# A change to a kernel

A Trainium2 kernel in raw Bass. Each change is traced through the code before it is run; then its result is given, and at the end why.

## The inputs

From the reference program:

~~~python
D_MODEL = 1024
BATCH = 1
SEQ = 256
DEPTH = 2
DEC_BATCH = 8
DEC_SEQ = 8
PAST_LEN = 2048
PAGE_SIZE = 128
PLE_DIM = 256
W_POOL = 512
POOL_WINDOWS = (2, 4, 8, 16)
N_POOL_GROUPS = 4
POOL_GROUP = W_POOL // N_POOL_GROUPS
POOL_BUF = max(POOL_WINDOWS) - 1
W_SCONV = 512
SCONV_K = 3
W_CCONV = 512
CCONV_K = 31
D_FF = 2816
N_BRANCH = 3
IN_COLS = W_POOL + 3 * W_SCONV + 2 * W_CCONV + N_BRANCH * D_MODEL
EPS = 1e-6
kernel_name = "hybrid_pool_shortconv_conformer_decoder_step"
~~~

The reference program's inputs, by name, type and shape:

~~~text
x_prompt: float32 [1, 256, 1024]
x_sample: float32 [8, 8, 1024]
p_prompt: float32 [2, 1, 256, 256]
p_sample: float32 [2, 8, 8, 256]
state_pool: float32 [2, 8, 15, 512]
state_sconv: float32 [2, 8, 2, 512]
state_cconv: float32 [2, 8, 30, 512]
g_f1_pre: float32 [2, 1024]
w_f1_gate: float32 [2, 1024, 2816]
w_f1_up: float32 [2, 1024, 2816]
w_f1_down: float32 [2, 2816, 1024]
g_f1_post: float32 [2, 1024]
g_mix_pre: float32 [2, 1024]
w_in: float32 [2, 1024, 6144]
pool_w: float32 [2, 4, 128, 128]
pool_scale: float32 [2, 512]
w_pool_out: float32 [2, 512, 1024]
sc_conv: float32 [2, 3, 512]
w_sc_out: float32 [2, 512, 1024]
cf_conv: float32 [2, 31, 512]
cf_conv_b: float32 [2, 512]
cf_ln_g: float32 [2, 512]
cf_ln_b: float32 [2, 512]
w_cf_out: float32 [2, 512, 1024]
w_o: float32 [2, 1024, 1024]
g_mix_post: float32 [2, 1024]
g_f2_pre: float32 [2, 1024]
w_f2_gate: float32 [2, 1024, 2816]
w_f2_up: float32 [2, 1024, 2816]
w_f2_down: float32 [2, 2816, 1024]
g_f2_post: float32 [2, 1024]
g_ple_pre: float32 [2, 1024]
w_ple_gate: float32 [2, 1024, 1024]
w_ple_proj: float32 [2, 256, 1024]
g_ple_post: float32 [2, 1024]
g_final: float32 [1024]
~~~

## The kernel

This version passes the check below. Parts that the changes do not touch are left out, as marked.

~~~python
from contextlib import ExitStack
import concourse.bass as bass
from concourse import mybir
F32 = mybir.dt.float32
F32R = mybir.dt.float32r
ALU = mybir.AluOpType
ACT = mybir.ActivationFunctionType
P = 128
DEPTH = 2
D = 1024
DFF = 2816
W = 512
PLE = 256
SEQ, NSEQ, SLEN = 256, 8, 8
T = SEQ + NSEQ * SLEN
TPAD = 384
DT, FT, WT, PT = D // P, DFF // P, W // P, PLE // P
EPS = 1e-6
CK, SK, WMAX = 31, 3, 16
CH, SH, AH = CK - 1, SK - 1, WMAX - 1
def padded(h):
    return h + SEQ + NSEQ * (h + SLEN)
PHASES = [("f1_up", FT // 2, DT), ("f1_dn", DT // 2, FT // 2),
# ... lines 24 to 28 left out
PAIRS = {n: p for n, p, _ in PHASES}
HALF = {n: t * P for n, _, t in PHASES}
# ... lines 31 to 33 left out
HMAX = max(HALF.values())
# ... lines 35 to 46 left out
NX = 5 * DT
# ... lines 48 to 52 left out
TAPS = [(k, t) for k in range(CK) for t in (0, 1)]
# ... lines 54 to 58 left out
_COLS = [("g_f1_post", DT), ("g_mix_pre", DT), ("g_mix_post", DT), ("g_f2_pre", DT), ("g_f2_post", DT),
         ("g_ple_pre", DT), ("g_ple_post", DT), ("g_next", DT), ("pool_scale", WT), ("cf_conv_b", WT),
         ("cf_ln_g", WT), ("cf_ln_b", WT), ("sc_conv", SK * WT), ("cf_conv", CK * WT)]
COL = {n: sum(k for _, k in _COLS[:i]) for i, (n, _) in enumerate(_COLS)}
NCOL = sum(k for _, k in _COLS)
FIRST_G = DEPTH * NCOL
COUNTS = FIRST_G + DT
NPAR = COUNTS + WT * AH
HISTORY = [WT * NSEQ * k for k in (CH, SH, AH)]
STATES = [WT * (NSEQ + 1) * k for k in (CH, SH, AH)]
def trunk(nc, x, par, side, early, w_proj, streams, y, states):
    with ExitStack() as ctx:
        def sb(name, cols, dt=F32, where=ctx):
            return where.enter_context(nc.sbuf_tensor(name, [P, *cols], dt))
        def sem(name):
            return ctx.enter_context(nc.semaphore(name))
        raw = sb("raw", [4, HMAX])
        w_hi_sb = sb("w_hi_sb", [4, HMAX], F32R)
        w_lo_sb = sb("w_lo_sb", [4, HMAX], F32R)
        h = sb("h", [DT, T])
        x_hi = sb("x_hi", [DT, T], F32R)
        x_lo = sb("x_lo", [DT, T], F32R)
# ... lines 81 to 84 left out
        sq = sb("sq", [2, T])
        ssq = sb("ssq", [TPAD])
        rb = sb("rb", [T])
        pars = sb("pars", [NPAR])
        cur = sb("cur", [NCOL])
        ones = sb("ones", [P])
# ... lines 91 to 93 left out
        root = sb("root", [3])
# ... lines 95 to 107 left out
        bg = sb("bg", [WT, T])
        cc = sb("cc", [WT, T])
# ... lines 110 to 115 left out
        gate = sb("gate", [DT, T])
        ps = ctx.enter_context(nc.psum_tensor("ps", [P, 8, 512], F32))
        STATB = 7
        bc = ps[:, STATB, 64:64 + T]
        FIRST_BANKS = (4, 5, 6, 3)
        PROJ = DT * PT * P
        proj_raw = gate[:, :, :].rearrange("p k t -> p (k t)")[:, 0:PROJ]
        proj_hi = x_hi[:, :, :].rearrange("p k t -> p (k t)")[:, 0:PROJ]
        proj_lo = x_lo[:, :, :].rearrange("p k t -> p (k t)")[:, 0:PROJ]
# ... lines 125 to 132 stand in the diff
        const_ready = sem("const_ready")
        w_hi = sem("w_hi")
        w_lo = sem("w_lo")
        halves_done = sem("halves_done")
        moved = sem("moved")
        squared = sem("squared")
        f_out = sem("f_out")
        summed = sem("summed")
        stat_full = sem("stat_full")
        root_ready = sem("root_ready")
        rinv_ready = sem("rinv_ready")
        bc_full = sem("bc_full")
        rb_ready = sem("rb_ready")
        par_ready = sem("par_ready")
        step_t = sem("step_t")
        h_ready = sem("h_ready")
# ... lines 149 to 157 left out
        x_ready = sem("x_ready")
# ... lines 159 to 188 left out
        stored = sem("stored")
        y_ready = sem("y_ready")
        tick = sem("tick")
        block = ctx.enter_context(nc.Block())
        def v_half(L, ph, pair, j):
            return L * NHALF + 4 * (PAIR0[ph] + pair) + j + 1
        def v_moved(L, ph, n):
            return L * NMOVED + MOVED0[ph] + n + 5
        def v_sq(L, name, m):
            return L * NSQ + (m + 1 if name is None else DT + SQ0[name] + m + 1)
        def v_f(L, n, m):
            return (L * 4 + n) * DT + m + 3
        def v_stat(L, name):
            return L * NSTAT + (1 if name is None else STAT[name] + 2)
# ... lines 203 to 214 left out
        def pad_prompt(t, hist_rows, at):
            return t[:, at:at + SEQ]
        def pad_sample(t, hist_rows, at, n=SLEN):
            return t[:, hist_rows + SEQ:].rearrange("p (s w) -> p s w", w=hist_rows + SLEN)[:, :, at:at + n]
        def part(i, buf, hist_rows, tile, at):
            row = buf[:, tile, :]
            return pad_sample(row, hist_rows, at) if i else pad_prompt(row, hist_rows, at)
        def tok(i, row):
# ... lines 223 to 246 stand in the diff
                sp.dma_start(hist[:, 0:PT * T + WT * P], early[bass.ds(L, 1), :, :].rearrange("a p n -> (a p) n")).then_inc(early_in, 16)
                for ph, n, _ in PHASES:
                    if ph == "f1_dn":
                        sp.wait_ge(pw_split, L * 2 + 4)
                        sp.dma_start(hist[:, 0:sum(HISTORY)],
                                     side[bass.ds(L, 1), :, :].rearrange("a p n -> (a p) n")).then_inc(side_in, 16)
                    if ph == "f2_dn":
                        sp.wait_ge(moved, v_moved(L, "out2", DT - 1))
                        sp.dma_start(proj_raw, w_proj[bass.ds(L, 1), :, :].rearrange("a p n -> (a p) n")).then_inc(proj_in, 16)
                    if n > 2:
                        with sp.Fori(1 if ph == "f1_up" else 0, n) as i:
                            load_pair(L, ph, i)
# ... lines 259 to 265 stand in the diff
            def products(out, w, n, rhs_hi, rhs_lo, start, stop):
                whi, wlo = w_hi_sb[:, w, n:n + P], w_lo_sb[:, w, n:n + P]
                pe.matmul(out, whi, rhs_hi, start=start, stop=False, skip_group_check=True)
                pe.matmul(out, whi, rhs_lo, start=False, stop=False, skip_group_check=True)
                return pe.matmul(out, wlo, rhs_hi, start=False, stop=stop, skip_group_check=True)
            def wait_half(L, ph, pair, j):
                pe.wait_ge(w_lo, v_half(L, ph, pair, j) + 4)
            def pair_of_x(L, ph, pair, moved0, between={}, stat=None, banks_free=False, xl=None):
                for j in range(4):
# ... lines 275 to 279 left out
                    for k in range(DT):
                        if xl is not None and j == 0:
                            pe.wait_ge(x_ready, xl + k + 1)
                        mm = products(ps[:, j, 0:T], j, k * P, x_hi[:, k, :], x_lo[:, k, :], k == 0, k == DT - 1)
                    mm.then_inc(halves_done, 1)
                    if j in between:
                        between[j](L, stat)
            def first_pair(L, ph, xl, stat):
                half = DT // 2
                def some(j, ks):
                    for k in ks:
                        mm = products(ps[:, FIRST_BANKS[j], 0:T], j, k * P, x_hi[:, k, :], x_lo[:, k, :], k == 0, k == DT - 1)
                    return mm
                for j in range(3):
                    wait_half(L, ph, 0, j)
                for k in range(half):
                    pe.wait_ge(x_ready, xl + k + 1)
                    for j in range(3):
                        some(j, [k])
                wait_half(L, ph, 0, 3)
                if ph == "pg":
                    pe.wait_ge(proj_act, (L + 1) * (DT - PROJ_DVE))
                some(3, range(half))
                for k in range(half, DT):
                    pe.wait_ge(x_ready, xl + k + 1)
                    for j in range(2):
                        mm = some(j, [k])
                        if k == DT - 1:
                            mm.then_inc(halves_done, 1)
                some(2, range(half, DT)).then_inc(halves_done, 1)
                some(3, [half])
                sums(L, stat)
                some(3, range(half + 1, DT - 1))
                spread(L, stat)
                some(3, [DT - 1]).then_inc(halves_done, 1)
# ... lines 315 to 317 left out
            def sums(L, name):
                n = WT if name == "ln" else DT
                pe.wait_ge(summed, v_sq(L, name, n - 1))
                for t in range(3):
                    mm = pe.matmul(ps[:, STATB, t:t + 1], ssq[:, t * P:(t + 1) * P], ones[:, 0:1], start=True, stop=True)
                mm.then_inc(stat_full, 1)
            def spread(L, name):
                pe.wait_ge(rinv_ready, v_stat(L, name))
                for t in range(3):
                    n = min(P, T - t * P)
                    mm = pe.matmul(ps[:, STATB, 64 + t * P:64 + t * P + n], rinv[:, t:t + 1].broadcast_to([P, P]),
                                   ident[:, 0:n], start=True, stop=True)
                mm.then_inc(bc_full, 1)
            def down(L, ph, banks_left, which, n):
                with pe.Fori(0, PAIRS[ph]) as i:
                    pe.wait_ge(moved, banks_left)
                    for j in range(4):
                        g, c = j % 2, j // 2
                        wait_half(L, ph, i, j)
                        if c == 0:
                            pe.wait_ge(f_out, v_f(L, n, 2 * i + g - 2))
                        pe.wait_ge(mid_ready, L * 2 * FT + which * FT + 2 + (c + 1) * (FT // 2))
                        for k in range(FT // 2):
                            m = c * (FT // 2) + k
                            mm = products(ps[:, g, 0:T], j, k * P, mid_hi[:, m, :], mid_lo[:, m, :], m == 0, m == FT - 1)
                        mm.then_inc(halves_done, 1)
            def narrow(L, ph, kt, rhs_hi, rhs_lo):
                for j in range(4):
                    wait_half(L, ph, 0, j)
                    for c in range(2):
                        q = 2 * j + c
                        pe.wait_ge(moved, v_moved(L, ph, q) - 4)
                        for k in range(kt):
# ... lines 351 to 359 stand in the diff
                down(L, "f1_dn", v_moved(L, "f1_up", 4 * PAIRS["f1_up"] - 3), 0, 0)
                keep_warm(WARM_SUM)
                sums(L, "post1")
                spread(L, "post1")
                keep_warm(WARM_X)
                first_pair(L, "glu", v_x(L, "b1", -1), "pre1")
                pair_of_x(L, "glu", 1, v_moved(L, "glu", 4), banks_free=True)
                for ph in ("short", "pool", "bgate", "gate0"):
                    for i in range(PAIRS[ph]):
# ... lines 369 to 394 left out
                for j in range(4):
                    wait_half(L, "wo", 1, j)
                    pe.wait_ge(f_out, v_f(L, 1, j))
                    for k in range(DT):
                        mm = products(ps[:, j, 0:T], j, k * P, x_hi[:, k, :], x_lo[:, k, :], k == 0, k == DT - 1)
# ... lines 400 to 409 left out
                def project(q):
                    if q == 5:
                        pe.wait_ge(f_out, v_f(L, 2, DT - 1))
                    if q == DT - 1:
                        pe.wait_ge(proj_act, L * (DT - PROJ_DVE) + 1)
                    for k in range(PT):
# ... lines 416 to 420 left out
                        mm = pe.matmul(out, proj_lo[:, c:c + P], ph, start=False, stop=k == PT - 1)
                    mm.then_inc(proj_done, 1)
# ... lines 423 to 425 left out
                sums(L, "post3")
                project(2)
                spread(L, "post3")
                for q in range(3, DT):
                    project(q)
                pe.wait_ge(proj_dve, L * PROJ_DVE + PROJ_DVE)
                first_pair(L, "pg", v_x(L, "b3", -1), "pre3")
                pair_of_x(L, "pg", 1, v_moved(L, "pg", 4), banks_free=True)
                keep_warm(2 * WARM_SUM)
# ... lines 435 to 441 stand in the diff
            def split(L, ph, pair, j):
                if j % 2 == 0:
                    act.wait_ge(raw_in[j // 2], (L * NPAIR + PAIR0[ph] + pair + 1) * 16)
                act.wait_ge(halves_done, v_half(L, ph, pair, j))
                n = HALF[ph]
                act.activation(w_hi_sb[:, j, 0:n], raw[:, j, 0:n], ACT.Copy).then_inc(w_hi, 1)
            def square(src, L, name, m, par):
                act.wait_ge(summed, v_sq(L, name, m - 2))
                act.activation(sq[:, par, :], src, ACT.Square).then_inc(squared, 1)
            def finish_root(L, name):
                act.wait_ge(stat_full, v_stat(L, name))
# ... lines 453 to 459 stand in the diff
            def output(src, L, name, m, par, gain):
                square(src, L, name, m, par)
                act.activation(f[:, bass.ds(m, 1), :] if not isinstance(m, int) else f[:, m, :], src, ACT.Copy,
                               scale=cur[:, bass.ds(COL[gain] + m, 1)] if not isinstance(m, int)
                               else cur[:, COL[gain] + m:COL[gain] + m + 1]).then_inc(f_out, 1)
            def last_output(src, L, name, m, par, gain, nxt):
                square(src, L, name, m, par)
                if name == "post4":
                    act.preload_act_table(ACT.Sqrt)
# ... lines 469 to 475 stand in the diff
            def keep_product(L, q):
                act.wait_ge(proj_done, L * DT + q + 1)
                act.activation(gate[:, q, :], ps[:, PROJ_BANKS[q], 0:T], ACT.Copy).then_inc(proj_act, 1)
            def chase(L, n, pre, gain):
                if n == 2:
                    keep_product(L, 3)
                    keep_product(L, 4)
                for m in range(1, DT + 1):
                    if m < DT:
                        act.wait_ge(h_ready, L * 4 * DT + n * DT + m + 1)
                        if n == 2:
                            act.wait_ge(proj_done, x_over_proj(L, m))
                        act.activation(x_hi[:, m, :], h[:, m, :], ACT.Copy,
                                       scale=cur[:, COL[gain] + m:COL[gain] + m + 1]).then_inc(xhi_ready, 1)
                    else:
                        act.wait_ge(h_ready, L * 4 * DT + n * DT + m)
                    if m > len(CHASE_SQ):
                        act.wait_ge(summed, v_sq(L, pre, m - 1 - len(CHASE_SQ)))
                    act.activation(CHASE_SQ[(m - 1) % len(CHASE_SQ)], h[:, m - 1, :], ACT.Square).then_inc(squared, 1)
                    if n == 2 and m + 4 < DT:
                        keep_product(L, m + 4)
# ... lines 497 to 537 left out
            tap_of_3 = iter(range(1, CK))
            def product3(L):
# ... lines 540 to 545 left out
                if k > RING3:
                    act.wait_ge(tap3, L * (CK - 1) + k - RING3)
                c = COL["cf_conv"] + k * WT + 3
                for i in range(2):
                    op = act.activation(tok(i, sg[:, k % RING3, :]), part(i, cbuf, CH, 3, k), ACT.Copy, scale=cur[:, c:c + 1])
                op.then_inc(prod3, 1)
            def gates(L, ph, group, name, m0, nxt, pair):
                for j in range(4):
                    split(L, nxt, pair, j)
                    sigmoid(gate[:, m0 + j, :], ga[:, j % 2, :], L, group, j)
# ... lines 556 to 574 stand in the diff
                chase(L, 0, "pre1", "g_mix_pre")
                keep_norm(L, "pre1", "glu")
                for pair in range(2):
                    nxt = [("glu", 1), ("short", 0)][pair]
                    for j in range(4):
                        if pair or j >= 2:
                            split(L, nxt[0], nxt[1], j)
                        if j % 2 == 1:
                            act.wait_ge(moved, v_moved(L, "glu", 4 * pair + j))
                            act.activation(sg[:, j // 2, :], gb[:, j // 2, :], ACT.Sigmoid).then_inc(sig, 1)
                for nxt in (("short", 1), ("pool", 0), ("bgate", 0), ("gate0", 0)):
# ... lines 586 to 600 left out
                for j in range(4):
                    split(L, "out1", 0, j)
                    sigmoid(gate[:, 4 + j, :], ga[:, j % 2, :], L, *(("gate1", 4 + j) if j < 2 else ("gate1b", j - 2)))
                    if j == 1:
                        for g in range(WT):
                            act.wait_ge(poolw_done, L * WT + g + 1)
                            act.activation(y0_hi[:, g, :], ps[:, POOLW_BANKS[g], 0:T], ACT.Copy,
                                           scale=cur[:, COL["pool_scale"] + g:COL["pool_scale"] + g + 1]).then_inc(ya_hi, 1)
# ... lines 609 to 621 left out
                for t in range(WT):
                    act.wait_ge(ln_step, L * 3 * WT + WT + t + 1)
                    act.activation(sg[:, t, :], cc[:, t, :], ACT.Sigmoid,
                                   scale=cur[:, COL["cf_ln_g"] + t:COL["cf_ln_g"] + t + 1],
                                   bias=cur[:, COL["cf_ln_b"] + t:COL["cf_ln_b"] + t + 1]).then_inc(ln_sig, 1)
# ... lines 627 to 641 left out
                for pair, nxt in ((0, ("wo", 1)), (1, ("f2_up", 0))):
                    for j in range(4):
                        act.wait_ge(halves_done, v_half(L, "wo", pair, j) + 4)
# ... lines 645 to 652 left out
                act.dma_start(states[bass.ds(L, 1), :, :].rearrange("a p n -> (a p) n"), hist[:, :]).then_inc(stored, 16)
                ffn(L, "f2_up", "f2_dn", "pg", "post3", "g_f2_post")
                chase(L, 2, "pre3", "g_ple_pre")
                keep_norm(L, "pre3", "pg")
                for m in range(DT):
                    pair, j = divmod(m, 4)
                    if pair == 0 and j >= 2:
                        split(L, "pg", 1, j)
                    if m >= 4:
                        act.wait_ge(ple_out, L * DT + m - 3)
                    sigmoid(sg[:, m % RING3, :], ga[:, m % 2, :], L, "pg", m)
# ... lines 664 to 677 stand in the diff
            act.wait_ge(stored, 16 * (DEPTH + 1 + 4))
        @block.vector
        def _(dve):
            def split(L, ph, pair, j):
                dve.wait_ge(w_hi, v_half(L, ph, pair, j))
                n = HALF[ph]
                dve.tensor_tensor(w_lo_sb[:, j, 0:n], raw[:, j, 0:n], w_hi_sb[:, j, 0:n].bitcast(F32),
                                  ALU.subtract).then_inc(w_lo, 1)
            def add_square(L, name, m, par, src=None):
                dve.wait_ge(squared, v_sq(L, name, m))
                first = isinstance(m, int) and m == 0
                src = sq[:, par, :] if src is None else src
                if first:
                    dve.tensor_copy(ssq[:, 0:T], src).then_inc(summed, 1)
                else:
                    dve.wait_ge(summed, v_sq(L, name, m - 1))
                    dve.tensor_tensor(ssq[:, 0:T], ssq[:, 0:T], src, ALU.add).then_inc(summed, 1)
            def invert(L, name):
                dve.wait_ge(root_ready, v_stat(L, name))
                dve.reciprocal(rinv[:, :], root[:, :]).then_inc(rinv_ready, 1)
# ... lines 698 to 701 left out
            def boundary(L, n, b, post, pre, gain, nxt):
                g = COL[gain]
                def step(i):
                    if i >= len(STEP):
                        dve.wait_ge(h_ready, L * 4 * DT + n * DT + i - len(STEP) + 1)
                    if i == DT - 1:
                        dve.wait_ge(f_out, v_f(L, n, i))
                    dve.tensor_tensor(STEP[i % len(STEP)], f[:, i, :], bc, ALU.mult).then_inc(step_t, 1)
                def x_low(m):
                    if m == 0:
                        dve.wait_ge(x0_hi, L * 4 + n + 1)
                    else:
                        dve.wait_ge(xhi_ready, v_xhi(L, b, m))
                    dve.scalar_tensor_tensor(x_lo[:, m, :], h[:, m, :], cur[:, g + m:g + m + 1],
                                             x_hi[:, m, :].bitcast(F32), ALU.mult, ALU.subtract).then_inc(x_ready, 1)
                if n == 2:
                    keep_product(L, 0)
                    keep_product(L, 1)
                invert(L, post)
                if n == 2:
                    keep_product(L, 2)
                dve.wait_ge(bc_full, v_stat(L, post))
                dve.wait_ge(f_out, v_f(L, n, DT - 2))
                step(0)
                dve.wait_ge(step_t, L * 4 * DT + n * DT + 1)
                dve.tensor_tensor(h[:, 0, :], h[:, 0, :], STEP[0], ALU.add).then_inc(h_ready, 1)
                step(1)
                dve.wait_ge(h_ready, L * 4 * DT + n * DT + 1)
                if n == 2:
                    dve.wait_ge(proj_done, x_over_proj(L, 0))
                dve.tensor_scalar(x_hi[:, 0, :], h[:, 0, :], cur[:, g:g + 1], None, ALU.mult).then_inc(x0_hi, 1)
                x_low(0)
                step(2)
                for i in range(2, DT + 1):
                    if i + 1 < DT:
                        step(i + 1)
                    x_low(i - 1)
                    if i == 4:
                        if n == 3:
                            dve.wait_ge(w_lo, v_half(L + 1, "f1_up", 0, 2) + 4)
                        split(*nxt, 3)
                    if 3 <= i < 3 + EARLY_ADDS:
                        add_square(L, pre, i - 3, None, CHASE_SQ[i - 3])
                for m in range(EARLY_ADDS, DT):
                    add_square(L, pre, m, None, CHASE_SQ[m % len(CHASE_SQ)])
# ... lines 747 to 794 left out
            todo = iter(TAPS)
            def long_taps(L, n):
                for _ in range(n):
# ... lines 798 to 801 left out
                    for i in range(2):
                        src, dst = part(i, cbuf, CH, t, k), tok(i, cc[:, t, :])
# ... lines 804 to 806 left out
                        else:
                            dve.wait_ge(tap, L * NTAP + 2 * TAP_AT[k - 1, t] + i + 1)
                            dve.scalar_tensor_tensor(dst, src, cur[:, c:c + 1], dst, ALU.mult, ALU.add).then_inc(tap, 1)
            NC3 = (2 * SK + 1) * WT
            def short_conv(L, t):
                dve.wait_ge(cv_ready, L * WT + t + 1)
                for k in range(SK):
                    c = COL["sc_conv"] + k * WT + t
                    for i in range(2):
                        src, dst = part(i, sbuf, SH, t, k), tok(i, f[:, t, :])
                        if k == 0:
                            dve.tensor_scalar(dst, src, cur[:, c:c + 1], None, ALU.mult).then_inc(c3, 1)
                        else:
                            dve.wait_ge(c3, L * NC3 + 2 * SK * t + 2 * (k - 1) + i + 1)
                            dve.scalar_tensor_tensor(dst, src, cur[:, c:c + 1], dst, ALU.mult, ALU.add).then_inc(c3, 1)
            def short_gate(L, t):
                dve.wait_ge(c3, L * NC3 + 2 * SK * (t + 1))
                dve.wait_ge(moved, v_moved(L, "bgate", t))
                dve.tensor_tensor(f[:, t, :], f[:, t, :], bg[:, t, :], ALU.mult).then_inc(c3, 1)
            dve.memset(ssq[:, T:TPAD], 0.0).then_inc(w_lo, 4)
            dve.memset(ones[:, :], 1.0).then_inc(moved, 4)
            dve.memset(meanw[:, :], 1.0 / W).then_inc(const_ready, 1)
# ... lines 829 to 845 stand in the diff
                keep_norm(L, 0, None, "f1_up")
                ffn(L, "f1_up", "f1_dn", "glu", 0, "post1")
                boundary(L, 0, "b1", "post1", "pre1", "g_mix_pre", (L, "glu", 0))
                keep_norm(L, 1, "pre1", "glu")
                for n, (ph, pair, nxt) in enumerate([("glu", 0, ("glu", 1)), ("glu", 1, ("short", 0)),
                                                     ("short", 0, ("short", 1)), ("short", 1, ("pool", 0))]):
                    for j in range(4):
                        dve.wait_ge(halves_done, v_half(L, ph, pair, j) + 4)
# ... lines 854 to 861 left out
                for j in range(4):
                    dve.wait_ge(halves_done, v_half(L, "pool", 0, j) + 4)
                    dve.tensor_tensor(part(0, abuf, AH, j, AH), prompt(ps[:, j, 0:T]), prompt(rb), ALU.mult)
                    dve.tensor_tensor(part(1, abuf, AH, j, AH), sample(ps[:, j, 0:T]), sample(rb), ALU.mult).then_inc(moved, 1)
# ... lines 866 to 959 left out
                def embed(m):
                    dve.wait_ge(sig, v_sig(L, "pg", m))
                    dve.tensor_tensor(gate[:, m, :], gate[:, m, :], sg[:, m % RING3, :], ALU.mult).then_inc(ple_out, 1)
                for m in range(DT):
                    pair, j = divmod(m, 4)
                    dve.wait_ge(halves_done, v_half(L, "pg", pair, j) + 4)
                    if m >= 2:
                        dve.wait_ge(sig, v_sig(L, "pg", m - 2))
                    move(ga[:, m % 2, :], (FIRST_BANKS if pair == 0 else range(4))[j])
                    if m >= 1:
                        embed(m - 1)
                    if m >= 2:
                        add_square(L, "post4", m - 2, m % 2)
                    if pair == 0 and j >= 2:
                        split(L, "pg", 1, j)
# ... lines 975 to 986 stand in the diff
                pool.wait_ge(s, value)
                pool.sem_inc(tick, 1)
            def update_h(L, n):
                for m in range(1, DT):
                    pool.wait_ge(step_t, L * 4 * DT + n * DT + m + 1)
                    pool.tensor_tensor(h[:, m, :], h[:, m, :], STEP[m % len(STEP)], ALU.add).then_inc(h_ready, 1)
            def hidden(L, ph, which, pair):
                for g in range(2):
# ... lines 995 to 997 left out
                    pool.tensor_tensor(gb[:, g, :], ga[:, g, :], gb[:, g, :], ALU.mult).then_inc(swi, 1)
                    pool.wait_ge(swi, n + 1)
                    pool.wait_ge(sig, v_sig(L, "f1" if which == 0 else "f2", m))
                    pool.tensor_tensor(gb[:, g, :], gb[:, g, :], sg[:, g, :], ALU.mult).then_inc(swi, 1)
# ... lines 1002 to 1005 left out
                    pool.tensor_tensor(lo, gb[:, g:g + 1, :], hi.bitcast(F32), ALU.subtract).then_inc(mid_ready, 1)
            NPS = sum(g + 1 + 3 + 1 + 1 for g in range(WT))
            steps = [sum(k + 1 + 5 for k in range(g)) for g in range(WT)]
            tap_of_3 = iter(range(1, CK))
# ... lines 1010 to 1018 left out
            def pooling(L, g):
                n = L * NPS + steps[g]
                w, wide = 2 << g, padded(AH)
                src, s = abuf[:, g, :], 0
                pool.wait_ge(moved, v_moved(L, "pool", g))
                for k in range(g + 1):
# ... lines 1025 to 1031 left out
                    src = dst
# ... lines 1033 to 1036 left out
                pool.tensor_scalar(src[:, AH:wide], src[:, AH:wide], 1.0 / w, None, ALU.mult).then_inc(pstep, 1)
# ... lines 1038 to 1040 left out
                pool.tensor_tensor(prompt(pmf), pad_prompt(src, AH, AH), pad_prompt(a, AH, AH), ALU.subtract).then_inc(pstep, 1)
                pool.tensor_tensor(sample(pmf), pad_sample(src, AH, AH), pad_sample(a, AH, AH), ALU.subtract).then_inc(pstep, 1)
# ... lines 1043 to 1048 left out
                pool.tensor_tensor(y1_lo[:, g, :], pmf[:, :], y1_hi[:, g, :].bitcast(F32), ALU.subtract).then_inc(pm_ready, 1)
                pool.wait_ge(pm_ready, L * WT + g + 1)
            pool.memset(ident[:, :], 0.0).then_inc(const_ready, 1)
            pool.memset(ga[:, 0, :], 0.0).then_inc(mid_ready, 2)
            pool.memset(ga[:, 1, :], 0.0).then_inc(halves_done, 4)
            pool.memset(gb[:, 1, :], 0.0).then_inc(stored, 16)
            pool.memset(sg[:, 1, :], 0.0).then_inc(f_out, 2)
            pool.memset(sg[:, 0, :], 0.0).then_inc(pw_split, 2)
            pool.wait_ge(const_ready, 4)
            pool.affine_select(out=ident[:, :], in_=ident[:, :], compare_op=ALU.not_equal, fill=1.0, base=0,
# ... lines 1059 to 1065 stand in the diff
                wait_alone(side_in, L * 16 + 16)
                at = 0
                for buf, k in ((cbuf, CH), (sbuf, SH), (abuf, AH)):
                    pool.memset(buf[:, :, 0:k], 0.0).then_inc(hist_in, 1)
                    for t in range(WT):
                        cp = pool.tensor_copy(pad_sample(buf[:, t, :], k, 0, k),
                                              hist[:, at:at + NSEQ * k].rearrange("p (s r) -> p s r", r=k))
                        at += NSEQ * k
# ... lines 1074 to 1100 left out
                at = 0
# ... lines 1102 to 1113 left out
                def add_branch(b):
                    for m in range(DT):
# ... lines 1116 to 1118 left out
                        pool.tensor_tensor(f[:, m, :], f[:, m, :], gb[:, m % 2, :], ALU.add).then_inc(added, 1)
                for t in range(1, WT):
                    if t == 1:
                        pool.wait_ge(tap, (L + 1) * NTAP)
                        pool.wait_ge(tap3, (L + 1) * (CK - 1))
                    else:
                        pool.wait_ge(ln_sum, L * (WT - 1) + t - 1)
                    pool.tensor_tensor(pmf[:, :], cc[:, 0, :] if t == 1 else pmf[:, :], cc[:, t, :], ALU.add).then_inc(ln_sum, 1)
                add_branch(1)
                for t in (1, 3):
                    pool.wait_ge(ln_step, L * 3 * WT + 2 * WT + t + 1)
                    pool.tensor_tensor(cc[:, t, :], cc[:, t, :], sg[:, t, :], ALU.mult).then_inc(silu_odd, 1)
                for t in (1, 3):
                    pool.wait_ge(yc_hi, L * WT + 2 + t // 2 + 1)
                    pool.tensor_tensor(y1_lo[:, t, :], cc[:, t, :], y1_hi[:, t, :].bitcast(F32), ALU.subtract).then_inc(yc_odd, 1)
                add_branch(2)
                update_h(L, 1)
# ... lines 1136 to 1148 stand in the diff
def _slots(halves):
    import numpy as np
    d, n, t = halves.shape[:3]
    a = halves.reshape(d, n // 2, 2, t, P, P).transpose(0, 1, 4, 2, 3, 5)
    return np.ascontiguousarray(a.reshape(d * (n // 2), P, 2 * t * P))
def _layout(i):
    import numpy as np
    i = {k: np.asarray(v) for k, v in i.items()}
# ... lines 1157 to 1167 left out
    gate = lambda n: z[:, 6 * WT + n * DT:6 * WT + (n + 1) * DT]
# ... lines 1169 to 1176 left out
    st["pg"] = _slots(_tiles(i["w_ple_gate"], DT, DT).swapaxes(1, 2))
# ... lines 1178 to 1181 left out
    nxt = np.concatenate([i["g_f1_pre"][1:], i["g_final"][None]])
    blocks = []
    for l in range(DEPTH):
        src = dict({n: i[n][l] for n, _ in _COLS if n != "g_next"}, g_next=nxt[l])
# ... lines 1186 to 1192 left out
    par = np.concatenate(blocks, 1)
# ... lines 1194 to 1207 left out
def kernel(**inputs):
# ... lines 1209 to 1221 left out
    s, at, new = r["out_states"], 0, {}
# ... lines 1223 to 1231 left out
~~~

## The check

Each version is built for the chip and then run in the instruction-level simulator with its race detector on. The run must end, and the outputs must be finite and agree with the reference within bounds. A version can fail by a data race, a semaphore race, a deadlock, NaN or inf, wrong values, a read of memory that it has not written, or a refusal by the build. The simulator fills memory that was never written with NaN and refuses most reads of bytes that still belong to an earlier tile.

## Change 1, to the kernel above

~~~diff
--- before.py
+++ after.py
@@ -125,8 +125,10 @@
         PROJ_BANKS = (4, 5, 6, 3, 2, 0, 1, 3)
         PROJ_DVE = 3
         POOLW_BANKS = (4, 5, 6, 0)
-        loaded = sem("loaded")
-        loaded_rest = sem("loaded_rest")
+        gain_in = sem("gain_in")
+        x_in = [sem("x_in0"), sem("x_in1")]
+        pars_in = sem("pars_in")
+        first_raw_in = sem("first_raw_in")
         raw_in = [sem("raw_in0"), sem("raw_in1")]
         early_in = sem("early_in")
         side_in = sem("side_in")
@@ -223,24 +225,35 @@
             return sample(row) if i else prompt(row)
         STEP = [ga[:, 0, :], ga[:, 1, :], gb[:, 0, :], gb[:, 1, :]]
         CHASE_SQ = [sg[:, i, :] for i in range(RING3)] + [sq[:, i, :] for i in range(2)]
+        END_SQ = [ssq[:, :]] + [bg[:, i, :] for i in range(WT)] + [cc[:, i, :] for i in range(WT - 1)]
+        ENDB = 2
         @block.sync
         def _(sp):
-            sp.dma_start(pars[:, :], par).then_inc(loaded, 16)
             def load_x(c):
                 k = slice(c * (DT // 2), (c + 1) * (DT // 2))
-                sp.dma_start(h[:, k, :], x.rearrange("p (k t) -> p k t", t=T)[:, k, :]).then_inc((loaded, loaded_rest)[c], 16)
-            load_x(0)
-            def load_pair(L, ph, pair, layer=None):
+                sp.dma_start(h[:, k, :], x.rearrange("p (k t) -> p k t", t=T)[:, k, :]).then_inc(x_in[c], 16)
+            def load_first(halves, signal):
+                n = HALF["f1_up"]
+                src = streams["f1_up"][halves[0] // 2, :, :].rearrange("p (h n) -> p h n", h=2)
+                at = halves[0] % 2
+                sp.dma_start(raw[:, halves[0]:halves[-1] + 1, 0:n], src[:, at:at + len(halves), :]).then_inc(signal, 16)
+            def load_pair(L, ph, pair):
                 src = streams[ph]
                 for s in range(2):
                     sp.wait_ge(w_lo, L * NHALF + 4 * (PAIR0[ph] + pair) + 2 * s + 2)
-                    row = ((L if layer is None else layer) * PAIRS[ph] + pair) * 2 + s
+                    row = (L * PAIRS[ph] + pair) * 2 + s
                     sp.dma_start(raw[:, 2 * s:2 * s + 2, 0:HALF[ph]],
                                  src[bass.ds(row, 1), :, :].rearrange("a p (h n) -> (a p) h n", h=2)
                                  ).then_inc(raw_in[s], 16)
-            load_pair(0, "f1_up", 0)
+            sp.dma_start(pars[:, FIRST_G:FIRST_G + DT], par[:, FIRST_G:FIRST_G + DT]).then_inc(gain_in, 16)
+            load_x(0)
+            load_first([0], first_raw_in)
             load_x(1)
-            with sp.Fori(0, DEPTH) as L:
+            load_first([1], raw_in[0])
+            load_first([2, 3], raw_in[1])
+            sp.dma_start(pars[:, 0:FIRST_G], par[:, 0:FIRST_G]).then_inc(pars_in, 16)
+            sp.dma_start(pars[:, COUNTS:NPAR], par[:, COUNTS:NPAR]).then_inc(pars_in, 16)
+            for L in range(DEPTH):
                 sp.wait_ge(stored, L * 16 + 16)
                 sp.sem_inc(tick, 1)
                 sp.wait_ge(pw_split, L * 2 + 2)
@@ -259,7 +272,13 @@
                     else:
                         for i in range(n):
                             load_pair(L, ph, i)
-                load_pair(L + 1, "f1_up", 0, layer=DEPTH - 1)
+                if L + 1 < DEPTH:
+                    load_pair(L + 1, "f1_up", 0)
+            for c in (0, 2):
+                sp.wait_ge(y_ready, 2 * c + 2)
+                sp.dma_start(y[:, 2 * c * T:(2 * c + 2) * T],
+                             f[:, 2 * c:2 * c + 2, :].rearrange("p k t -> p (k t)")).then_inc(stored, 16)
+            sp.wait_ge(stored, 16 * (DEPTH + 1 + 4))
         @block.tensor
         def _(pe):
             WARM_SUM, WARM_X = 4, 9
@@ -351,9 +370,32 @@
                             mm = products(ps[:, q % 4, 0:T], j, k * 2 * P + c * P, rhs_hi[:, k, :], rhs_lo[:, k, :],
                                           k == 0, k == kt - 1)
                     mm.then_inc(halves_done, 1)
+            def very_first_pair():
+                for j in range(4):
+                    wait_half(0, "f1_up", 0, j)
+                    for k in range(DT):
+                        if j == 0:
+                            pe.wait_ge(x_ready, k + 1)
+                        if j == 3 and k == DT // 2:
+                            sums(0, None)
+                        if j == 3 and k == DT - 1:
+                            spread(0, None)
+                        mm = products(ps[:, FIRST_BANKS[j], 0:T], j, k * P, x_hi[:, k, :], x_lo[:, k, :], k == 0, k == DT - 1)
+                    mm.then_inc(halves_done, 1)
+            def last_sums():
+                for m in range(DT):
+                    pe.wait_ge(squared, v_sq(DEPTH, None, m))
+                    for t in range(3):
+                        n = min(P, (T if m else TPAD) - t * P)
+                        mm = pe.matmul(ps[0:n, ENDB, t:t + 1], END_SQ[m][:, t * P:t * P + n], ones[:, 0:1],
+                                       start=m == 0 and t == 0, stop=m == DT - 1, skip_group_check=True)
+                mm.then_inc(stat_full, 1)
             pe.wait_ge(const_ready, 6)
-            with pe.Fori(0, DEPTH) as L:
-                first_pair(L, "f1_up", L * NX, None)
+            for L in range(DEPTH):
+                if L == 0:
+                    very_first_pair()
+                else:
+                    first_pair(L, "f1_up", L * NX, None)
                 pair_of_x(L, "f1_up", 1, v_moved(L, "f1_up", 4), banks_free=True)
                 with pe.Fori(2, PAIRS["f1_up"]) as i:
                     pair_of_x(L, "f1_up", i, v_moved(L, "f1_up", 4 * i))
@@ -435,7 +477,7 @@
                 sums(L, "post4")
                 spread(L, "post4")
                 keep_warm(WARM_X)
-            sums(DEPTH, None)
+            last_sums()
             spread(DEPTH, None)
         @block.scalar
         def _(act):
@@ -453,7 +495,7 @@
                 twice = 4.0 if name in ("post1", "post3") else 1.0
                 width = W if name == "ln" else D
                 e = eps[:, 1:2] if twice == 4.0 else eps[:, 0:1]
-                act.activation(root[:, :], ps[:, STATB, 0:3], ACT.Sqrt, bias=e, scale=twice / width).then_inc(root_ready, 1)
+                act.activation(root[:, :], ps[:, ENDB if L == DEPTH else STATB, 0:3], ACT.Sqrt, bias=e, scale=twice / width).then_inc(root_ready, 1)
             def keep_rb(L, name):
                 act.wait_ge(bc_full, v_stat(L, name))
                 act.activation(rb[:, :], bc, ACT.Copy).then_inc(rb_ready, 1)
@@ -469,7 +511,7 @@
                 else:
                     split(*nxt, 3)
                 finish_root(L, name)
-                if name == "post4":
+                if name == "post4" and nxt:
                     split(*nxt, 2)
                     split(*nxt, 3)
                 act.activation(f[:, m, :], src, ACT.Copy, scale=cur[:, COL[gain] + m:COL[gain] + m + 1]).then_inc(f_out, 1)
@@ -556,19 +598,29 @@
                     product3(L)
             act.wait_ge(const_ready, 6)
             act.preload_act_table(ACT.Sqrt)
+            act.wait_ge(gain_in, 16)
+            n = HALF["f1_up"]
             for m in range(DT):
                 if m == 0:
-                    act.wait_ge(loaded, 32)
+                    act.wait_ge(x_in[0], 16)
                 if m == DT // 2:
-                    for j in range(4):
-                        split(0, "f1_up", 0, j)
-                    act.wait_ge(loaded_rest, 16)
+                    act.wait_ge(first_raw_in, 16)
+                    act.activation(w_hi_sb[:, 0, 0:n], raw[:, 0, 0:n], ACT.Copy).then_inc(w_hi, 1)
+                    act.wait_ge(x_in[1], 16)
                 act.activation(x_hi[:, m, :], h[:, m, :], ACT.Copy,
                                scale=pars[:, FIRST_G + m:FIRST_G + m + 1]).then_inc(xhi_ready, 1)
-                if m >= 2:
-                    act.wait_ge(summed, m - 1)
-                act.activation(sq[:, m % 2, :], h[:, m, :], ACT.Square).then_inc(squared, 1)
-            with act.Fori(0, DEPTH) as L:
+            for j in (1, 2, 3):
+                if j < 3:
+                    act.wait_ge(raw_in[j // 2], 16)
+                act.activation(w_hi_sb[:, j, 0:n], raw[:, j, 0:n], ACT.Copy).then_inc(w_hi, 1)
+                if j < 3:
+                    for m in range((j - 1) * (DT // 2), j * (DT // 2)):
+                        if m >= 2:
+                            act.wait_ge(summed, m - 1)
+                        act.activation(sq[:, m % 2, :], h[:, m, :], ACT.Square).then_inc(squared, 1)
+            for L in range(DEPTH):
+                tap_of_3 = iter(range(1, CK))
+                nxt_layer = (L + 1, "f1_up", 0) if L + 1 < DEPTH else None
                 keep_norm(L, None, "f1_up")
                 act.wait_ge(par_ready, L + 1)
                 ffn(L, "f1_up", "f1_dn", "glu", "post1", "g_f1_post")
@@ -664,14 +716,17 @@
                     if m:
                         act.wait_ge(ple_out, L * DT + m)
                         output(gate[:, m - 1, :], L, "post4", m - 1, (m - 1) % 2, "g_ple_post")
-                    if pair == 1 and j < 2:
-                        split(L + 1, "f1_up", 0, j)
+                    if pair == 1 and j < 2 and nxt_layer:
+                        split(*nxt_layer, j)
                 act.wait_ge(ple_out, L * DT + DT)
-                last_output(gate[:, DT - 1, :], L, "post4", DT - 1, 1, "g_ple_post", (L + 1, "f1_up", 0))
-                chase(L, 3, "pre4", "g_next")
+                last_output(gate[:, DT - 1, :], L, "post4", DT - 1, 1, "g_ple_post", nxt_layer)
+                if nxt_layer:
+                    chase(L, 3, "pre4", "g_next")
+            for m in range(DT):
+                act.wait_ge(h_ready, DEPTH * 4 * DT - DT + m + 1)
+                act.activation(END_SQ[m][:, 0:T], h[:, m, :], ACT.Square).then_inc(squared, 1)
             finish_root(DEPTH, None)
-            keep_rb(DEPTH, None)
-            for c in range(4):
+            for c in (1, 3):
                 act.wait_ge(y_ready, 2 * c + 2)
                 act.dma_start(y[:, 2 * c * T:(2 * c + 2) * T],
                               f[:, 2 * c:2 * c + 2, :].rearrange("p k t -> p (k t)")).then_inc(stored, 16)
@@ -829,17 +884,20 @@
             dve.memset(eps[:, 0:1], EPS).then_inc(const_ready, 1)
             dve.memset(eps[:, 1:2], 4 * EPS).then_inc(const_ready, 1)
             for m in range(DT):
-                if m == 0:
-                    dve.wait_ge(loaded, 32)
                 if m == DT // 2:
-                    for j in range(4):
-                        split(0, "f1_up", 0, j)
-                    dve.wait_ge(loaded_rest, 16)
+                    split(0, "f1_up", 0, 0)
                 dve.wait_ge(xhi_ready, m + 1)
                 dve.scalar_tensor_tensor(x_lo[:, m, :], h[:, m, :], pars[:, FIRST_G + m:FIRST_G + m + 1],
                                          x_hi[:, m, :].bitcast(F32), ALU.mult, ALU.subtract).then_inc(x_ready, 1)
-                add_square(0, None, m, m % 2)
-            with dve.Fori(0, DEPTH) as L:
+            for j in (1, 2, 3):
+                split(0, "f1_up", 0, j)
+                if j < 3:
+                    for m in range((j - 1) * (DT // 2), j * (DT // 2)):
+                        add_square(0, None, m, m % 2)
+            dve.wait_ge(pars_in, 32)
+            for L in range(DEPTH):
+                todo = iter(TAPS)
+                nxt_layer = (L + 1, "f1_up", 0) if L + 1 < DEPTH else None
                 dve.wait_ge(x_ready, L * NX + DT)
                 dve.tensor_copy(cur[:, :], pars[:, bass.ds(L * NCOL, NCOL)]).then_inc(par_ready, 1)
                 dve.wait_ge(par_ready, L + 1)
@@ -975,12 +1033,26 @@
                 embed(DT - 1)
                 for m in (DT - 2, DT - 1):
                     add_square(L, "post4", m, m % 2)
-                boundary(L, 3, "b4", "post4", "pre4", "g_next", (L + 1, "f1_up", 0))
+                if nxt_layer:
+                    boundary(L, 3, "b4", "post4", "pre4", "g_next", nxt_layer)
+            invert(DEPTH - 1, "post4")
+            dve.wait_ge(bc_full, v_stat(DEPTH - 1, "post4"))
+            steps = DEPTH * 4 * DT - DT
+            for m in range(DT + 1):
+                if m < DT:
+                    if m >= len(STEP):
+                        dve.wait_ge(h_ready, steps + m - len(STEP) + 1)
+                    if m in (0, DT - 1):
+                        dve.wait_ge(f_out, v_f(DEPTH - 1, 3, m if m else DT - 2))
+                    dve.tensor_tensor(STEP[m % len(STEP)], f[:, m, :], bc, ALU.mult).then_inc(step_t, 1)
+                if m:
+                    dve.wait_ge(step_t, steps + m)
+                    dve.tensor_tensor(h[:, m - 1, :], h[:, m - 1, :], STEP[(m - 1) % len(STEP)], ALU.add).then_inc(h_ready, 1)
             invert(DEPTH, None)
-            dve.wait_ge(rb_ready, DEPTH * 4 + 1)
+            dve.wait_ge(bc_full, v_stat(DEPTH, None))
             for m in range(DT):
                 c = COL["g_next"] + m
-                dve.scalar_tensor_tensor(f[:, m, :], h[:, m, :], cur[:, c:c + 1], rb[:, :], ALU.mult, ALU.mult).then_inc(y_ready, 1)
+                dve.scalar_tensor_tensor(f[:, m, :], h[:, m, :], cur[:, c:c + 1], bc, ALU.mult, ALU.mult).then_inc(y_ready, 1)
         @block.gpsimd
         def _(pool):
             def wait_alone(s, value):
@@ -1059,7 +1131,8 @@
                                pattern=[[-1, P]], channel_multiplier=1).then_inc(const_ready, 1)
             pool.wait_ge(const_ready, 5)
             pool.memset(gb[:, 0, :], 0.0).then_inc(const_ready, 1)
-            with pool.Fori(0, DEPTH) as L:
+            for L in range(DEPTH):
+                tap_of_3 = iter(range(1, CK))
                 with pool.Fori(0, PAIRS["f1_up"]) as i:
                     hidden(L, "f1_up", 0, i)
                 update_h(L, 0)
@@ -1136,13 +1209,14 @@
                 with pool.Fori(0, PAIRS["f2_up"]) as i:
                     hidden(L, "f2_up", 1, i)
                 update_h(L, 2)
-                wait_alone(w_lo, v_half(L, "pg", 1, 3) + 4)
-                for j in range(3):
-                    pool.wait_ge(w_hi, v_half(L + 1, "f1_up", 0, j))
-                    n = HALF["f1_up"]
-                    pool.tensor_tensor(w_lo_sb[:, j, 0:n], raw[:, j, 0:n], w_hi_sb[:, j, 0:n].bitcast(F32),
-                                       ALU.subtract).then_inc(w_lo, 1)
-                update_h(L, 3)
+                if L + 1 < DEPTH:
+                    wait_alone(w_lo, v_half(L, "pg", 1, 3) + 4)
+                    for j in range(3):
+                        pool.wait_ge(w_hi, v_half(L + 1, "f1_up", 0, j))
+                        n = HALF["f1_up"]
+                        pool.tensor_tensor(w_lo_sb[:, j, 0:n], raw[:, j, 0:n], w_hi_sb[:, j, 0:n].bitcast(F32),
+                                           ALU.subtract).then_inc(w_lo, 1)
+                    update_h(L, 3)
 def _tiles(w, rows, cols):
     w = w.reshape(*w.shape[:-2], rows, P, cols, P)
     return w.swapaxes(-3, -2)
~~~

### Trace

1. The hunks, in order.
- Semaphores: `loaded` and `loaded_rest` go; `gain_in`, `x_in[0..1]`, `pars_in` and `first_raw_in` come.
- `END_SQ` names eight views (ssq, bg 0-3, cc 0-2), and `ENDB = 2`.
- Sync: pars in three DMAs, x in two, the first weight halves in three. The loop over L is Python, the next-layer load is conditional, and Sync stores y chunks 0 and 2.
- Tensor: `very_first_pair` and `last_sums` are added, the latter in bank 2.
- Scalar: root is read from bank `ENDB` at L == DEPTH, splits for a third layer go, the prologue is reordered, final squares go to END_SQ, and `keep_rb(DEPTH)` goes.
- Vector: the prologue is reordered, a last-layer tail replaces `boundary(1, 3, ...)`, and the final scaling reads `bc`.
- GpSimd: the loop is Python, and the next-layer splits and `update_h(L, 3)` run only for L = 0.

2. Input loads. Does each first reader of pars, h and raw see its DMA? Scalar waits `gain_in` 16 before reading pars[FIRST_G+m], `x_in[0]` 16 at m = 0 and `x_in[1]` 16 at m = 4. Vector reads the same h and gains only after `xhi_ready` m+1, so it inherits those waits. The other pars columns come in two DMAs on `pars_in`; Vector waits 32, the full count of both, before copying `cur`. COUNTS = FIRST_G + DT, so the three ranges tile NPAR. Pooling on GpSimd waits `moved` of "pool", which Vector increments after that wait. The Trainium skill's page on DMA says only the full count proves that data landed, and each wait here takes the full count. Closed.

3. First weight halves. `load_first([0])` takes row 0, half 0; `[1]` takes row 0, `at` = 1; `[2, 3]` takes row 1, both halves. Each half is HALF = 1024 columns. Scalar waits `first_raw_in` for half 0, `raw_in[0]` 16 for half 1 and `raw_in[1]` 16 for halves 2 and 3. Can a later load satisfy a 16 early? Pair 1, s = 0 waits w_lo >= 6, which is the initial 4 plus two splits, after Scalar has read halves 0 and 1. It brings `raw_in[0]` to 32, what `split` expects for pair 1. No early satisfaction is possible.

4. Prologue, for deadlock. Scalar order: x 0-3, half 0, x 4-7, half 1, squares 0-3, half 2, squares 4-7, half 3. Vector order: x_lo 0-3, split 0, x_lo 4-7, split 1, adds 0-3, split 2, adds 4-7, split 3. Square 2 waits summed 1, from add 0, which needs squared 1 and split 1 (w_hi 2); both precede square 2 on Scalar. Square 4 waits summed 3, add 2's value. Square 7 waits summed 6. `sq` slot m % 2 is rewritten only after add m-2. The dropped `halves_done` waits were 1 to 4, met already by the initial memset's 4, and w_hi_sb has no earlier reader. The order advances.

5. `very_first_pair`. Half 0 waits w_lo 5 and x_ready 1..8. Halves 1-3 wait w_lo 6, 7, 8. At j = 3, k = 4, `sums(0, None)` waits summed 8; adds 4-7 precede split 3 on Vector. Bank 7 gets the sums while the open group is in bank 3, so no accumulation bits are shared. At k = 7, `spread` needs the inverse; halves 0-2 have by then raised halves_done to 7, as in `first_pair` at its `sums`. The bodies of `keep_norm` are left out, but the counts offered to them are no lower at that point. The four increments match v_half.

6. Python loops. Do one-shot iterators run dry at L = 1? `todo` is reset in Vector's loop, and `tap_of_3` in Scalar's and GpSimd's; the printed `long_taps` closes over the rebound name. The printed lines show no other iterator. Constants such as `L * NHALF` keep the same values, now as integers. Vector's `steps` integer belongs to another function than GpSimd's list.

7. Last layer without its successor. `nxt_layer` is None at L = 1. Scalar skips splits and `chase`, Vector skips `boundary`, GpSimd skips splits and `update_h`, Sync skips the load. In `last_output` the `split(*nxt, 3)` under `else` belongs to names other than post4. Tensor needs no weights after L = 1, so no skipped increment is awaited by the printed lines.

8. Vector's tail. `steps` = 64 - 8 = 56. m = 0 waits f_out (1·4+3)·8+6+3 = 65; m = 7 waits 66. Step m's product is awaited at 56 + m + 1 before its add. Step 4 reuses ga 0 and waits h_ready 57, the add of tile 0, issued at m = 1. Step 7 waits 60, add 3, issued at m = 4. The final m = 8 adds tile 7, bringing h_ready to 64. GpSimd no longer touches these counts. Closed.

9. Final squares. Scalar waits 57..64 and writes eight distinct views, so no slot is reused. Could a prior reader of ssq still be active? h_ready 57 follows `bc_full` of post4, which follows `stat_full` and its reads of ssq. bg and cc were last used before that layer's later phases; the printed consumers sit behind the chain to h_ready. `squared` follows v_sq(DEPTH, None, m), replacing pre4's eight counts.

10. `last_sums` accumulation. m = 0, t = 0 starts with 128 output partitions in bank 2, clearing bits over all four quadrants, as the Trainium skill's page on PSUM describes. t = 1 and 2 at m = 0 have start False on cleared columns and overwrite. Is column 2 defined in partitions 64-127? At m = 0 n = 128 reads ssq 256:384, whose 320:384 tail is the zero memset; Scalar writes only 0:T. For m >= 1, n = 64 and views of width 320 stay in bounds. Later trips add. Earlier readers of bank 2, the pg moves, precede h_ready. All 8 × 3 products precede the `stat_full` increment.

11. Bank clashes and the end. Tensor writes bank 2 while Vector reads `bc` in bank 7: distinct banks. Scalar reads bank 2 after `stat_full`; `spread(DEPTH)` writes bank 7 after `rinv_ready`, past Vector's steps. The final op has one PSUM input, `bc`, after `bc_full`. Stores: y_ready 2 and 6 on Sync, 4 and 8 on Scalar; `stored` totals 16 + 32 + 64 = 112, the awaited value. Sync's wait for 32 at L = 1 cannot be fed by y.

12. Weighing. No printed line gives an unordered access, unmet wait or illegal operand. The riskiest new access is the start-once accumulation over three columns in bank 2; it closes through the 128-wide first matmul and the zero tail of ssq. The residue is in left-out bodies. A pass is forecast.

Verdict before the run: it passes the check (chance of passing: 84 in 100).

### Result

The version passed the check. It also gave the right result on a Trainium2 chip.

## Why change 1 passed

A near version failed with a data race:

~~~text
PsumBankConflict: PSUM bank conflict (core 0): PE WRITE(ps) and the earlier DVE READ(ps) both use PSUM bank 7, partitions 0-31, and nothing orders them: the earlier instruction is DVE instruction #1552 and engine PE is only synchronized with DVE instructions through #1547.
Prior Instruction I-11953 : DVE TensorTensor wait:S[h_ready]>=57 out=[dt.float32@ga_set:[[640, 128], [1, 320]]] in=[dt.float32@f_set+1280:[[2560, 128], [1, 320]], dt.float32@ps_set+3648:[[4096, 128], [1, 320]]] op=AluOpType.mult  update:S[step_t]++1
[cut]
~~~

From that version to this one:

~~~diff
--- before.py
+++ after.py
@@ -226,5 +226,6 @@
         STEP = [ga[:, 0, :], ga[:, 1, :], gb[:, 0, :], gb[:, 1, :]]
         CHASE_SQ = [sg[:, i, :] for i in range(RING3)] + [sq[:, i, :] for i in range(2)]
-        END_SQ = [bg[:, i, :] for i in range(WT)] + [cc[:, i, :] for i in range(WT)]
+        END_SQ = [ssq[:, :]] + [bg[:, i, :] for i in range(WT)] + [cc[:, i, :] for i in range(WT - 1)]
+        ENDB = 2
         @block.sync
         def _(sp):
@@ -386,6 +387,6 @@
                     pe.wait_ge(squared, v_sq(DEPTH, None, m))
                     for t in range(3):
-                        n = min(P, T - t * P)
-                        mm = pe.matmul(ps[0:n, STATB, t:t + 1], END_SQ[m][:, t * P:t * P + n], ones[:, 0:1],
+                        n = min(P, (T if m else TPAD) - t * P)
+                        mm = pe.matmul(ps[0:n, ENDB, t:t + 1], END_SQ[m][:, t * P:t * P + n], ones[:, 0:1],
                                        start=m == 0 and t == 0, stop=m == DT - 1, skip_group_check=True)
                 mm.then_inc(stat_full, 1)
@@ -495,5 +496,5 @@
                 width = W if name == "ln" else D
                 e = eps[:, 1:2] if twice == 4.0 else eps[:, 0:1]
-                act.activation(root[:, :], ps[:, STATB, 0:3], ACT.Sqrt, bias=e, scale=twice / width).then_inc(root_ready, 1)
+                act.activation(root[:, :], ps[:, ENDB if L == DEPTH else STATB, 0:3], ACT.Sqrt, bias=e, scale=twice / width).then_inc(root_ready, 1)
             def keep_rb(L, name):
                 act.wait_ge(bc_full, v_stat(L, name))
@@ -724,5 +725,5 @@
             for m in range(DT):
                 act.wait_ge(h_ready, DEPTH * 4 * DT - DT + m + 1)
-                act.activation(END_SQ[m], h[:, m, :], ACT.Square).then_inc(squared, 1)
+                act.activation(END_SQ[m][:, 0:T], h[:, m, :], ACT.Square).then_inc(squared, 1)
             finish_root(DEPTH, None)
             for c in (1, 3):
~~~

The easiest break is in the last layer's tail, where `last_sums` runs while Vector is still reading `bc` from bank 7 in its later steps. The line that keeps it right is `mm = pe.matmul(ps[0:n, ENDB, t:t + 1], ...)` with `ENDB = 2`.

The near version wrote `STATB`, which is bank 7. In its message the earlier instruction reads f at 1280 (4 × 320, tile 4) and ps at 3648 (7 × 512 + 64, `bc`), with `h_ready` >= 57: the step for m = 4. Counting back from #1552, #1547 is the add to h tile 0. Its `h_ready` lets Scalar's first square, and so the Tensor matmul, proceed.

The rule is in the message and the PSUM skill page: two engines on one bank and quadrant need an order, even at different columns.

`spread(DEPTH, None)` still writes bank 7, but waits for `rinv_ready`. `invert(DEPTH, None)` gives that only after `root_ready`, which follows all eight squares and therefore all eight adds.

Bank 2 has no earlier sums in column 2, partitions 64-127. `END_SQ[0] = ssq` with `TPAD` makes the first trip 128 wide there, over the zeroed tail, while Scalar writes only `[:, 0:T]`.

The trace in hindsight. The forecast was right. Step 11 decided it: Tensor in bank 2 while Vector reads `bc` in bank 7, then `spread` held behind `rinv_ready`. Step 10 gives the other half, the 128-wide first trip (384 - 256 = 128) over the zeroed tail. Step 12 ranks the accumulation as the riskiest access; the near version's run broke on the bank instead.

Step 5 leaned on the unprinted bodies of `keep_norm`, and step 9 on the left-out users of bg and cc and the left-out tables behind `v_sq`. The pass settles these for the simulator; the chip's right result is reported separately.

To carry over. When a reduction is made to start while another engine still reads a broadcast in PSUM, check which bank each uses, not only the columns. If the reduction moves to a fresh bank, check also who writes every partition that the next reader takes.
